# A change to a kernel

A Trainium2 kernel in raw Bass. Each change is traced through the code before it is run; then its result is given, and at the end why.

## The inputs

From the reference program:

~~~python
D_MODEL = 1024
BATCH = 1
SEQ = 256
DEPTH = 2
N_HEADS = 8
N_KV_HEADS = 2
HEAD_DIM = 128
Q_GROUP = N_HEADS // N_KV_HEADS
WINDOW = 128
BLOCK = 128
ROPE_THETA = 500000.0
ROPE_DIM = HEAD_DIM // 4
D_RNN = D_MODEL
N_RNN_BLOCKS = 4
RNN_BLOCK_W = D_RNN // N_RNN_BLOCKS
RNN_CONV_W = 4
RG_C = 8.0
D_FF = 3 * D_MODEL
FFN_CONV_W = 3
D_PLE = 256
LN_EPS = 1e-5
DN_ALPHA = (2 * DEPTH) ** 0.25
DN_BETA = (8 * DEPTH) ** -0.25
Q_WIDTH = N_HEADS * HEAD_DIM
KV_WIDTH = N_KV_HEADS * HEAD_DIM
IN_SIZES = (Q_WIDTH, KV_WIDTH, KV_WIDTH, D_RNN, D_RNN, D_MODEL, D_MODEL)
D_IN = sum(IN_SIZES)
kernel_name = "hybrid_swa_rglru_bidir_encoder"
_drawn_inputs = setup_inputs
def setup_inputs(seed: int = 0) -> dict:
    key = jax.random.key(seed)
    ks = jax.random.split(key, 32)
    f32 = jnp.float32
    L = DEPTH
    def nrm(k, shape, scale):
        return jax.random.normal(k, shape, f32) * scale
    rad = jax.random.uniform(ks[10], (L, 2, D_RNN), f32, 0.9, 0.999)
    return {
        "x": jax.random.normal(ks[0], (BATCH, SEQ, D_MODEL), f32),
        "p": jax.random.normal(ks[1], (DEPTH, BATCH, SEQ, D_PLE), f32),
        "ln_in_g": 1.0 + nrm(ks[2], (D_MODEL,), 0.02),
        "ln_in_b": nrm(ks[3], (D_MODEL,), 0.02),
        "w_in": nrm(ks[4], (L, D_MODEL, D_IN), D_MODEL ** -0.5),
        "attn_sink": nrm(ks[5], (L, N_HEADS), 0.5),
        "rnn_conv_w": nrm(ks[6], (L, 2, RNN_CONV_W, D_RNN), RNN_CONV_W ** -0.5),
        "rnn_conv_b": nrm(ks[7], (L, 2, D_RNN), 0.02),
        "rg_w_a": nrm(ks[8], (L, 2, N_RNN_BLOCKS, RNN_BLOCK_W, RNN_BLOCK_W), RNN_BLOCK_W ** -0.5),
        "rg_b_a": nrm(ks[9], (L, 2, D_RNN), 0.02),
        "rg_w_x": nrm(ks[11], (L, 2, N_RNN_BLOCKS, RNN_BLOCK_W, RNN_BLOCK_W), RNN_BLOCK_W ** -0.5),
        "rg_b_x": nrm(ks[12], (L, 2, D_RNN), 0.02),
        "rg_lambda": jnp.log(rad) - jnp.log1p(-rad),
        "w_proj_attn": nrm(ks[13], (L, Q_WIDTH, D_MODEL), Q_WIDTH ** -0.5),
        "w_proj_rnn": nrm(ks[14], (L, D_RNN, D_MODEL), D_RNN ** -0.5),
        "w_out": nrm(ks[15], (L, D_MODEL, D_MODEL), DN_BETA * D_MODEL ** -0.5),
        "ln1_g": 1.0 + nrm(ks[16], (L, D_MODEL), 0.02),
        "ln1_b": nrm(ks[17], (L, D_MODEL), 0.02),
        "w_up": nrm(ks[18], (L, D_MODEL, 2 * D_FF), D_MODEL ** -0.5),
        "ffn_conv_w": nrm(ks[19], (L, FFN_CONV_W, D_FF), FFN_CONV_W ** -0.5),
        "ffn_conv_b": nrm(ks[20], (L, D_FF), 0.02),
        "w_down": nrm(ks[21], (L, D_FF, D_MODEL), DN_BETA * D_FF ** -0.5),
        "w_ple": nrm(ks[22], (L, D_PLE, D_MODEL), DN_BETA * D_PLE ** -0.5),
        "w_ple_gate": nrm(ks[23], (L, D_MODEL, D_MODEL), D_MODEL ** -0.5),
        "ln2_g": 1.0 + nrm(ks[24], (L, D_MODEL), 0.02),
        "ln2_b": nrm(ks[25], (L, D_MODEL), 0.02),
    }
def setup_inputs(seed=0):
    import zlib
    import numpy as np
    out = dict(_drawn_inputs(seed))
    spreads = {}
    factors = {'ln_in_g': 2.684,
     'attn_sink': 64.0,
     'rnn_conv_b': 5.351,
     'rg_b_a': 41.678,
     'rg_b_x': 31.023,
     'ffn_conv_b': 8.0,
     'ln_in_b': 4.951}
    for name, (base, spread) in spreads.items():
        noise = np.random.default_rng([zlib.crc32(name.encode()), seed]).standard_normal(out[name].shape)
        drawn = base * np.exp(spread * noise) if base else spread * noise
        out[name] = __import__('jax').numpy.asarray(drawn.astype(out[name].dtype))
    for name, factor in factors.items():
        out[name] = (out[name] * factor).astype(out[name].dtype)
    return out
~~~

## The kernel

This version passes the check below. Parts that the changes do not touch are left out, as marked.

~~~python
from contextlib import ExitStack
import numpy as np
import concourse.bass as bass
from concourse import mybir
F32 = mybir.dt.float32
F32R = mybir.dt.float32r
I32 = mybir.dt.int32
ALU = mybir.AluOpType
ACT = mybir.ActivationFunctionType
AX_X = mybir.AxisListType.X
P = 128
DEPTH, SEQ, D = 2, 256, 1024
HEADS, KV_HEADS, HEAD_DIM = 8, 2, 128
GROUP = HEADS // KV_HEADS
# ... lines 15 to 19 left out
TT = SEQ // P
KT = D // P
# ... lines 22 to 25 left out
FF_GROUPS = D_FF // 512
LAST = FF_GROUPS - 1
D_PLE = 256
LN_EPS = 1e-5
ALPHA = float((2 * DEPTH) ** 0.25)
SCALE = float(HEAD_DIM) ** -0.5
# ... lines 32 to 39 left out
UNITS = {
# ... lines 41 to 83 left out
    at = n - ITEM[l, "q0", 0]
# ... lines 85 to 91 left out
HOME, FORMER, LOADED = [], [], []
# ... lines 93 to 123 left out
PRODUCT = {}
for _l in range(DEPTH):
    for _name, _part in in_pe_order(_l):
        PRODUCT[_l, _name, _part] = len(PRODUCT) + 1
# ... lines 128 to 147 left out
for _l in range(DEPTH):
    _units = units_in_pe_order(_l)
    _open = {}
    for _at, (_name, _part) in enumerate(_units):
        if _name not in _open or _part is not None:
            _busy = [pair for name, pair in _open.items() if name != _name and (name, None) in _units[_at:]]
            _pair = min((pair for pair in range(2) if pair not in _busy), key=lambda pair: _touched[pair])
            for _b in range(2):
                _bank = 2 * _pair + _b
                RING[_l, _name, _b if _part is None else (_part, _b)] = (_bank, _uses[_bank])
                _uses[_bank] += 1
            _open[_name] = _pair
        _touched[_open[_name]] = _l * len(_units) + _at
QK_PAIRS = (4, 0, 1, 2, 3)
GROUPS = 2 * RNN_BLOCKS // 2
# ... lines 163 to 168 stand in the diff
PER = dict(
    ln_step=2 * TT * LN_STEPS, ln_norm=4 * TT, x_turned=3 * 4, x_hi=3 * 4, x_ready=3 * 4,
    rope_step=6, qk_turned=5, qk_ready=5,
    scores=ROUNDS, soft_step=6 * ROUNDS, exp_done=5 * ROUNDS, probs=ROUNDS, probs_turned=ROUNDS,
    probs_back=ROUNDS, mixed=ROUNDS, attn_hi=ROUNDS, attn_ready=ROUNDS,
    param_step=16, param_exp=1, conv_base=8, conv_step=48, rin_hi=8, rin_ready=8,
    decay=16, pair_ready=8, m2_done=8, gated=8, root=GROUPS, rg_step=3 * GROUPS, scanned=GROUPS,
    rnn_step=4, yr_gelu=1, rnn_hi=2, rnn_ready=2, merge=4, p_turned=1, p_hi=1, p_ready=1,
    taken=24, gate_base=12, tap_step=36, gelu=12, hidden=12, f_hi=12, f_ready=12, added=2 * TT, ple_step=2,
# ... lines 178 to 183 stand in the diff
            return ctx.enter_context(nc.sbuf_tensor("sb_" + name, shape, dt))
        def sem(name):
            return ctx.enter_context(nc.semaphore(name))
        def again(name, shape, dt, at):
            return nc.alloc_sbuf_tensor_at("sb_" + name, shape, dt, offset=at)
        def sb_at(name, shape, dt=F32):
            at = -(-nc.sbuf_base // 32) * 32
            return sb(name, shape, dt), at
        w_hi = sb("w_hi", [P, W_SLOTS, 2048], F32R)
        w_lo, at = sb_at("w_lo", [P, W_SLOTS, 2048], F32R)
        raw = again("raw", [P, W_SLOTS, 2048], F32, at)
        x_both = sb("x_both", [P, KT, 2, SEQ], F32R)
        x_hi, x_lo = x_both[:, :, 0, :], x_both[:, :, 1, :]
        a_hi = sb("a_hi", [P, KT, SEQ], F32R)
        a_lo = sb("a_lo", [P, KT, SEQ], F32R)
        r_hi = sb("r_hi", [P, KT, SEQ], F32R)
        r_lo, at = sb_at("r_lo", [P, KT, SEQ], F32R)
        r_raw = again("r_raw", [P, KT * SEQ], F32, at)
        h = sb("h", [P, TT, D])
        lnp = sb("lnp", [P, 2, D])
# ... lines 204 to 209 left out
        hb, at = sb_at("hb", [P, KT, SEQ])
# ... lines 211 to 214 left out
        soft = sb("soft", [P, GROUP, SEQ])
        pT = sb("pT", [P, TT, GROUP, P])
        scan_in, at = sb_at("scan_in", [P, 2, 4, SEQ])
# ... lines 218 to 231 left out
        rope_t = [buf.rearrange("p (i t h c) -> p i t h c", i=2, t=TT, h=QK_HEADS)
                  for buf in (soft[:, :, :].rearrange("p i s -> p (i s)")[:, 0:2 * rope_size],
                              pT[:, :, :, :].rearrange("p a g t -> p (a g t)")[:, 0:2 * rope_size])]
        second = [buf.rearrange("p (i d s) -> p i d s", i=2, d=2)
                  for buf in (soft[:, :, :].rearrange("p i s -> p (i s)"),
                              pT[:, :, :, :].rearrange("p a g t -> p (a g t)"))]
# ... lines 238 to 241 left out
        lo_at = [w_lo[:, i] for i in range(W_SLOTS)] + [hb_lo[:, :], whole(r_lo[:, :, :])]
        masks = sb("masks", [P, 2, P])
        ident = sb("ident", [P, P])
# ... lines 245 to 250 stand in the diff
        s_emptied = [sem(f"bank_emptied{i}") for i in range(4)]
        s_split = sem("split")
        s_hi_part = sem("hi_part")
        s_products = sem("products")
        s_ln_step = sem("ln_step")
        s_ln_norm = sem("ln_norm")
        s_x_turned = sem("x_turned")
        s_x_hi = sem("x_hi")
        s_x_ready = sem("x_ready")
# ... lines 260 to 281 left out
        s_root = sem("root")
# ... lines 283 to 297 left out
        s_f_hi = sem("f_hi")
        s_f_ready = sem("f_ready")
        s_added = sem("added")
# ... lines 301 to 307 stand in the diff
        s_ffnp = sem("ffn_params_loaded")
        s_p = sem("p_loaded")
        s_const = sem("constants")
# ... lines 311 to 316 left out
        def value(name, l, count):
            return l * PER[name] + count + BASE.get(name, 0)
# ... lines 319 to 322 left out
        def all_emptied(eng, l, keys):
# ... lines 324 to 327 left out
            for bank, count in latest.items():
                eng.wait_ge(s_emptied[bank], count + 1)
# ... lines 330 to 337 left out
        def _(sp):
            def item_source(n):
                l, name, part = ITEMS[n]
                kind, src, first = UNITS[name]
# ... lines 342 to 352 left out
            def load_item(n):
                former = FORMER[n]
                if former == "state":
                    sp.wait_ge(s_rnn_ready, value("rnn_ready", ITEMS[n][0], 2))
                elif former == "rnn":
                    sp.wait_ge(s_products, PRODUCT[ITEMS[n][0], "pr1", 1])
                elif former is not None:
                    sp.wait_ge(s_products, last_product(former))
                home = HOME[n]
                parts = item_source(n)
                step = item_size(n) // len(parts)
                for i, src in enumerate(parts):
                    dst = raw_at[home][:, i * step:(i + 1) * step].rearrange("p (k n) -> p k n", k=src.shape[1])
                    sp.dma_start(dst, src).then_inc(s_raw[home], 16)
            def load_norm(l, n):
                if n == 0:
                    sp.wait_ge(s_ln_norm, value("ln_norm", l, 0))
# ... lines 370 to 381 stand in the diff
                    for i, signal in enumerate((s_raw_first, s_raw[HOME[0]])):
                        dst = raw_at[HOME[0]][:, 1024 * i:1024 * i + 1024].rearrange("p (k n) -> p k n", k=2)
                        sp.dma_start(dst, item_source(0)[0][:, 2 * i:2 * i + 2]).then_inc(signal, 16)
                    sp.dma_start(h[:, 1, :], a["x"][0, P:SEQ, :]).then_inc(s_h[1], 16)
                else:
                    load_item(head)
                    load_norm(l, 0)
                for n in range(head + 1, head + 3):
                    load_item(n)
                sp.wait_ge(s_rnn_ready, value("rnn_ready", l, 0))
                sp.dma_start(rnnp[:], a["rnnp"][bass.ds(l, 1)].rearrange("a p d k c -> p (a d) k c")
                             ).then_inc(s_small, 16)
# ... lines 394 to 399 stand in the diff
                for n in range(ITEM[l, "gr0", 0], ITEM[l, "wo0", 0]):
                    load_item(n)
                load_norm(l, 1)
                sp.dma_start(p_in, a["p"][bass.ds(l, 1), 0].rearrange("a (t q) c -> q (a t) c", q=P)
                             ).then_inc(s_p, 16)
                for n in range(ITEM[l, "wo0", 0], ITEM[l, f"d{LAST}", 1] + 1):
                    load_item(n)
            sp.wait_ge(s_ln_norm, value("ln_norm", DEPTH, 0))
            sp.dma_start(lnp[:], a["ln"][2 * DEPTH:2 * DEPTH + 1].to_broadcast((P, 2, D))).then_inc(s_lnp, 16)
            for t in range(TT):
                for i, (begin, end) in enumerate(LAST_PIECES):
                    sp.wait_ge(s_last_ready, len(LAST_PIECES) * t + i + 1)
                    sp.dma_start(out[0, t * P:(t + 1) * P, begin:end], h[:, t, begin:end]).then_inc(s_out, 16)
            sp.wait_ge(s_out, 16 * TT * len(LAST_PIECES))
        @block.gpsimd
        def _(pool):
            nc.gpsimd.memset(ident[:], 0.0).then_inc(s_const, 1)
            nc.gpsimd.memset(masks[:], 0.0).then_inc(s_const, 1)
            pool.wait_ge(s_const, 2)
            nc.gpsimd.affine_select(out=ident[:], in_=ident[:], compare_op=ALU.not_equal, fill=1.0, base=0,
                                    pattern=[[-1, P]], channel_multiplier=1).then_inc(s_const, 1)
            nc.gpsimd.affine_select(out=masks[:, 0, :], in_=masks[:, 0, :], compare_op=ALU.is_ge, fill=MASKED,
# ... lines 422 to 427 stand in the diff
                nc.tensor.matmul(dst, lhs[0], rhs[0], start=first, stop=False)
                nc.tensor.matmul(dst, lhs[0], rhs[1], start=False, stop=False)
                return nc.tensor.matmul(dst, lhs[1], rhs[0], start=False, stop=last)
# ... lines 431 to 434 left out
            def token_part(l, name, hh, t, left):
# ... lines 436 to 438 left out
                for k in range(4):
                    kk = 4 * hh + k
                    cols = slice(512 * k, 512 * k + 512)
# ... lines 442 to 504 left out
            def down_part(l, j, hh, t, halves=(0, 1)):
                hi, lo = weights(l, f"d{j}", hh)
                for c in halves:
                    for k in range(2):
                        cols = slice(1024 * k + 512 * c, 1024 * k + 512 * (c + 1))
                        kk = 4 * (j % 2) + 2 * hh + k
# ... lines 511 to 516 left out
            def last_columns(l):
                for i in range(2):
                    key = (l, f"v{LAST}", (0, i))
                    pe.wait_ge(s_emptied[RING[key][0]], read_out(*key))
                    for hh in range(2):
                        hi, lo = weights(l, f"d{LAST}", hh)
                        for k in range(2):
                            at = 1024 * k + 512 + 256 * i
                            kk = 4 * (LAST % 2) + 2 * hh + k
# ... lines 526 to 535 left out
            def last_down_units(l):
                for t in range(TT):
                    for hh in range(2):
                        if t == 0:
                            pe.wait_ge(s_f_ready, value("f_ready", l, 2 * (LAST - 1) + hh + 1))
# ... lines 541 to 545 left out
                    for c in range(2):
# ... lines 547 to 549 left out
                        if (t, c) == (0, 0):
                            pe.wait_ge(s_f_ready, value("f_ready", l, 2 * LAST + 1))
# ... lines 552 to 554 left out
                        if (t, c) == (0, 0):
                            pe.wait_ge(s_f_ready, value("f_ready", l, 2 * LAST + 2))
                        down_part(l, LAST, 1, t, [c]).then_inc(s_products, 1)
                        if (t, c) == (1, 0) and l + 1 < DEPTH:
                            turn_h(l + 1, 0, 0, [1])
            def high_pass(l, name, hh, t, ready, x, ks=range(4)):
                n = ITEM[l, name, hh]
                hi = hi_at[HOME[n]]
                if n == 0 and ks[-1] < 2:
                    pe.wait_ge(s_hi_first, 1)
                else:
                    pe.wait_ge(s_hi_part, n + 1)
# ... lines 567 to 577 stand in the diff
                high_pass(l, name, hh, t, ready, x_hi)
                high_pass(l, name, hh, t, ready, x_lo)
            def low_pass(l, name, hh, t):
                hi, lo = weights(l, name, hh)
                for k in range(4):
                    last = nc.tensor.matmul(bank_of(l, name, t), x_hi[:, 4 * hh + k, t * P:(t + 1) * P],
# ... lines 584 to 602 stand in the diff
                    low_pass(l, name, 0, 0)
                    low_pass(l, name, 0, 1).then_inc(s_products, 1)
                    low_pass(l, name, 1, 0).then_inc(s_products, 1)
                    low_pass(l, name, 1, 1).then_inc(s_products, 1)
            def query_units(l):
                x = (x_hi, x_lo)
                x_ready(l, 1)
                token_part(l, "q0", 0, 0, x)
                x_ready(l, 2)
                token_part(l, "q0", 1, 0, x).then_inc(s_products, 1)
                turn_h(l, 0, 1, [0])
                token_part(l, "q1", 0, 0, x)
                turn_h(l, 0, 1, [1])
                x_ready(l, 3)
                token_part(l, "q0", 0, 1, x).then_inc(s_products, 1)
                x_ready(l, 4)
                token_part(l, "q0", 1, 1, x).then_inc(s_products, 1)
# ... lines 620 to 627 stand in the diff
                last.then_inc(s_x_turned, 1)
            def turn_h(l, norm, t, halves=(0, 1)):
                for c in halves:
                    pe.wait_ge(s_ln_norm, value("ln_norm", l, 2 * (TT * norm + t) + c + 1))
                    turn_rows(h, t, c)
            def x_ready(l, count):
                pe.wait_ge(s_x_ready, value("x_ready", l, count))
# ... lines 635 to 756 left out
        def _(act):
            def split_hi(n):
                home, size = HOME[n], item_size(n)
                act.wait_ge(s_raw[home], LOADED[n])
                at = slice(1024 if n == 0 else 0, size)
                nc.scalar.copy(hi_at[home][:, at], raw_at[home][:, at]).then_inc(s_hi_part, 1)
            def split_first_half():
                act.wait_ge(s_raw_first, 16)
                nc.scalar.copy(hi_at[HOME[0]][:, 0:1024], raw_at[HOME[0]][:, 0:1024]).then_inc(s_hi_first, 1)
            split = [0]
            def split_to(l, name, part, ahead=AHEAD):
                while split[0] <= min(ITEM[l, name, part] + ahead, len(ITEMS) - 1):
                    split_hi(split[0])
                    split[0] += 1
            def x_parts(l, count, banks, scale):
                for i, (t, c) in enumerate(banks):
# ... lines 773 to 778 stand in the diff
                nc.scalar.activation(dst, bank_of(*key), func, scale=scale).then_inc(s_emptied[RING[key][0]], 1)
            def conv_base(l, i):
                direction, b = divmod(i, RNN_BLOCKS)
# ... lines 782 to 786 left out
                for j in range(2):
                    ft = 2 * b + j
                    last = nc.scalar.activation(xc[:, i % 2, j, :], xT[:, ft, :], ACT.Identity,
                                                bias=rnnp[:, direction, ft, 4:5], scale=rnnp[:, direction, ft, 0:1])
                last.then_inc(s_conv_base, 1)
            def conv_hi(l, i):
                direction, b = divmod(i, RNN_BLOCKS)
                act.wait_ge(s_conv_step, value("conv_step", l, 6 * (i + 1)))
                if direction:
                    act.wait_ge(s_products, PRODUCT[l, "rg0", (b, 1)])
                nc.scalar.activation(r_hi[:, 2 * b:2 * b + 2, :], xc[:, i % 2], ACT.Copy,
                                     scale=1.0).then_inc(s_rin_hi, 1)
            def gate_curves(l, i):
# ... lines 800 to 805 left out
                for g, dst in ((0, ta), (1, tx)):
                    key = (l, name, (b, g))
                    act.wait_ge(s_products, PRODUCT[key])
                    for d in range(2):
                        last = nc.scalar.activation(dst[:, i % 2, d, :], bank_of(*key)[:, SEQ * d:SEQ * (d + 1)],
                                                    ACT.Tanh, bias=rnnd[:, g, direction, 2 * b + d:2 * b + d + 1],
                                                    scale=0.5)
# ... lines 813 to 817 left out
                for d in range(2):
                    ft = 2 * b + d
                    last = nc.scalar.activation(decay_a[:, at + d, :], ta[:, i % 2, d, :], ACT.Exp,
                                                bias=coef[:, 1, direction, ft:ft + 1],
                                                scale=coef[:, 1, direction, ft:ft + 1])
                last.then_inc(s_decay, 1)
                for d in range(2):
                    ft = 2 * b + d
                    last = nc.scalar.activation(root_m[:, at + d, :], ta[:, i % 2, d, :], ACT.Tanh,
                                                bias=coef[:, 0, direction, ft:ft + 1],
                                                scale=coef[:, 0, direction, ft:ft + 1])
# ... lines 829 to 831 left out
            def root(l, g):
                act.wait_ge(s_m2_done, value("m2_done", l, 2 * g + 2))
                nc.scalar.activation(root_m[:, :, :], root_m[:, :, :], ACT.Sqrt, scale=0.25).then_inc(s_root, 1)
            def rnn_out(l, c):
                act.wait_ge(s_rnn_step, value("rnn_step", l, 2 * c + 2))
                nc.scalar.activation(r_hi[:, 4 * c:4 * c + 4, :], hf[:, 4 * c:4 * c + 4, :], ACT.Copy,
                                     scale=1.0).then_inc(s_rnn_hi, 1)
            def exponentials(l, r):
                act.wait_ge(s_soft_step, value("soft_step", l, 6 * r + 4))
                for i in range(GROUP):
                    nc.scalar.activation(soft[:, i, :], misc[:, i // 2, SEQ * (i % 2):SEQ * (i % 2 + 1)], ACT.Exp,
                                         bias=sm[:, 1, i:i + 1], scale=SCALE,
# ... lines 844 to 849 left out
            def attn_out(l, r):
                g, b = divmod(r, TT)
                act.wait_ge(s_mixed, value("mixed", l, r + 1))
                nc.scalar.activation(a_hi[:, GROUP * g:GROUP * (g + 1), b * P:(b + 1) * P], misc[:, 2, :].rearrange("p (i t) -> p i t", i=GROUP), ACT.Copy,
                                     scale=1.0).then_inc(s_attn_hi, 1)
# ... lines 855 to 863 left out
            def gate_base(l, j, hh):
# ... lines 865 to 870 left out
                for d in range(2):
                    ft = 4 * j + 2 * hh + d
                    last = nc.scalar.activation(tmp[:, hh + 2 * (j % 2), d, :], half_of("g")[:, hh, d, :], ACT.Identity,
                                                bias=ffnp[:, ft, 3:4], scale=ffnp[:, ft, 1:2])
# ... lines 875 to 879 left out
            def hidden_hi(l, j, hh):
                act.wait_ge(s_hidden, value("hidden", l, 2 * j + hh + 1))
                if j >= 2 and hh == 0:
                    act.wait_ge(s_products, PRODUCT[l, f"d{j - 2}", 1])
                at = 4 * (j % 2) + 2 * hh
                nc.scalar.activation(a_hi[:, at:at + 2, :], tmp[:, hh + 2 * (j % 2)], ACT.Copy,
                                     scale=1.0).then_inc(s_f_hi, 1)
            def qk_copies(l, steps):
                for i in steps:
                    act.wait_ge(s_qk_turned, value("qk_turned", l, i + 1))
                    nc.scalar.copy(qkT[:, 2 * QK_PAIRS[i]:2 * QK_PAIRS[i] + 2, :].rearrange("p k s -> p (k s)"),
                                   misc[:, min(i, 3), :]).then_inc(s_qk_ready, 1)
            def unit_out(l, name):
                for t in range(TT):
# ... lines 894 to 896 left out
                    elif name == "kv":
                        act.wait_ge(s_products, PRODUCT[l, "kv", t])
                        nc.scalar.copy(qk[:, t, HEADS:QK_HEADS, :].rearrange("p h d -> p (h d)"),
                                       bank_of(l, "kv", t)[:, 0:KV_WIDTH])
                        nc.scalar.copy(v[:, t].rearrange("p h d -> p (h d)"),
                                       bank_of(l, "kv", t)[:, KV_WIDTH:2 * KV_WIDTH]).then_inc(
                            s_emptied[RING[l, "kv", t][0]], 1)
                    else:
                        dst, c = (ga if name[:2] == "ga" else gr), int(name[2])
                        out_of(l, name, t, dst[:, t, 512 * c:512 * c + 512], ACT.Tanh, 0.5)
# ... lines 907 to 910 left out
                at = 4 * unit + 2 * hh
                out_of(l, f"yr{unit}", hh, yg[:, at:at + 2, :].rearrange("p k s -> p (k s)"), func)
            def pg_out(l, c, t):
# ... lines 914 to 928 stand in the diff
                split_to(l, "q0", 1)
                unit_out(l, "q0")
                split_to(l, "q1", 0)
# ... lines 932 to 993 left out
                nc.scalar.activation(whole(a_hi[:, 0:2, :]), misc[:, 1, :], ACT.Copy,
                                     scale=1.0).then_inc(s_p_hi, 1)
# ... lines 996 to 1035 left out
            for t in range(TT):
                act.wait_ge(s_last_step, LAST_STEPS * t + 8)
                nc.scalar.activation(mv[:, t, 2:3], mv[:, t, 2:3], ACT.Sqrt).then_inc(s_last_root, 1)
        @block.vector
        def _(dve):
            def split_lo(n):
                home, size = HOME[n], item_size(n)
                dve.wait_ge(s_hi_part, n + 1)
                nc.vector.tensor_tensor(lo_at[home][:, 0:size], raw_at[home][:, 0:size],
                                        hi_at[home][:, 0:size].bitcast(F32), ALU.subtract).then_inc(s_split, 1)
            split = [0]
            def split_to(l, name, part, ahead=AHEAD):
                while split[0] <= min(ITEM[l, name, part] + ahead, len(ITEMS) - 1):
                    split_lo(split[0])
                    split[0] += 1
            def norm_step(l, n, t, k):
                dve.wait_ge(s_ln_step, value("ln_step", l, STATS_DONE[n][t] + k))
            def norm_stats(l, n, t, c):
                nc.vector.bn_stats(st[:, t, c, :], h[:, t, 512 * c:512 * c + 512]).then_inc(s_ln_step, 1)
            def norm_rest(l, n, t):
                norm_step(l, n, t, 0)
                nc.vector.memset(mv[:, t, 6:7], 0.0)
                nc.vector.bn_aggr(mv[:, t, 0:2], st[:, t, 0:2]).then_inc(s_ln_step, 1)
                norm_step(l, n, t, 1)
                mean, var = mv[:, t, 0:1], mv[:, t, 1:2]
                var_eps, nhalf, y, u = (mv[:, t, i:i + 1] for i in range(2, 6))
                nc.vector.tensor_scalar(var_eps, var, LN_EPS, None, ALU.add).then_inc(s_ln_step, 1)
                nc.vector.tensor_scalar(nhalf, var, LN_EPS, -0.5, ALU.add, ALU.mult).then_inc(s_ln_step, 1)
                norm_step(l, n, t, 2)
                nc.vector.tensor_scalar(y.bitcast(I32), var_eps.bitcast(I32), -0.5, RSQRT_MAGIC,
                                        ALU.mult, ALU.add).then_inc(s_ln_step, 1)
                for i in range(3):
                    norm_step(l, n, t, 4 + 2 * i)
                    nc.vector.scalar_tensor_tensor(out=u, in0=y, scalar=y, in1=nhalf, op0=ALU.mult,
                                                   op1=ALU.mult).then_inc(s_ln_step, 1)
                    norm_step(l, n, t, 5 + 2 * i)
# ... lines 1072 to 1081 stand in the diff
                    norm_step(l, n, t, 11 + c)
# ... lines 1083 to 1098 stand in the diff
                if t == 0:
                    dve.wait_ge(s_ple_step, value("ple_step", DEPTH, 0))
                if t == 1:
                    dve.wait_ge(s_products, PRODUCT[DEPTH - 1, f"d{LAST - 1}", 1])
                    at = h[:, 1, 512:1024]
                    nc.vector.tensor_tensor(at, at, misc[:, 3, :], ALU.add).then_inc(s_last_columns, 1)
                for i, (begin, end) in enumerate(LAST_PIECES):
                    done = PRODUCT[DEPTH - 1, f"d{LAST}", (t, begin // 512)]
                    bank = misc[:, 2 * t + begin // 512, begin % 512:begin % 512 + end - begin]
                    if (t, i) == (1, 1):
                        dve.wait_ge(s_last_columns, 1)
                    if t and i:
                        done = done - 2 + i
                        bank = bank_of(DEPTH - 1, f"v{LAST}", (0, i - 1))[:, 0:256]
                    dve.wait_ge(s_products, done)
                    at = h[:, t, begin:end]
                    nc.vector.tensor_tensor(at, at, bank, ALU.add).then_inc(s_last_step, 1)
                    step(2 * i + 1)
                    nc.vector.bn_stats(st[:, t, i, :], at).then_inc(s_last_step, 1)
                step(2 * len(LAST_PIECES))
                nc.vector.bn_aggr(mv[:, t, 0:2], st[:, t, 0:len(LAST_PIECES)]).then_inc(s_last_step, 1)
                step(7)
                mean, var = mv[:, t, 0:1], mv[:, t, 1:2]
                root, nhalf, y, u = (mv[:, t, i:i + 1] for i in range(2, 6))
                nc.vector.tensor_scalar(root, var, LN_EPS, None, ALU.add).then_inc(s_last_step, 1)
                nc.vector.tensor_scalar(nhalf, var, LN_EPS, -0.5, ALU.add, ALU.mult).then_inc(s_last_step, 1)
                dve.wait_ge(s_lnp, 32 * DEPTH + 16)
                def centred(c):
                    at = slice(512 * c, 512 * c + 512)
                    nc.vector.scalar_tensor_tensor(out=h[:, t, at], in0=h[:, t, at], scalar=mean, in1=lnp[:, 0, at],
                                                   op0=ALU.subtract, op1=ALU.mult).then_inc(s_last_step, 1)
                centred(0)
                dve.wait_ge(s_last_root, t + 1)
                nc.vector.reciprocal(y, root).then_inc(s_last_step, 1)
# ... lines 1133 to 1140 left out
                for begin, end in LAST_PIECES:
                    nc.vector.scalar_tensor_tensor(out=h[:, t, begin:end], in0=h[:, t, begin:end], scalar=y,
                                                   in1=lnp[:, 1, begin:end], op0=ALU.mult,
                                                   op1=ALU.add).then_inc(s_last_ready, 1)
            def x_parts(l, count, banks, scale):
                for i, (t, c) in enumerate(banks):
                    dve.wait_ge(s_x_hi, value("x_hi", l, count + i + 1))
                    nc.vector.scalar_tensor_tensor(
                        out=x_lo[:, 4 * c:4 * c + 4, t * P:(t + 1) * P],
                        in0=misc[:, 2 * t + c, :].rearrange("p (k t) -> p k t", k=4), scalar=scale,
                        in1=x_hi[:, 4 * c:4 * c + 4, t * P:(t + 1) * P].bitcast(F32),
                        op0=ALU.mult, op1=ALU.subtract).then_inc(s_x_ready, 1)
# ... lines 1153 to 1194 left out
            def softmax_max(l, r):
# ... lines 1196 to 1200 left out
                nc.vector.tensor_tensor(other, other, mask, ALU.add).then_inc(s_soft_step, 1)
# ... lines 1202 to 1210 left out
                nc.vector.tensor_tensor(sm[:, 2, :], sm[:, 1, :], sink[:, heads], ALU.add).then_inc(s_soft_step, 1)
            def softmax_norm(l, r):
                dve.wait_ge(s_exp_done, value("exp_done", l, 5 * r + 5))
                nc.vector.tensor_tensor(sm[:, 5, :], sm[:, 3, :], sm[:, 4, :], ALU.add).then_inc(s_soft_step, 1)
                dve.wait_ge(s_soft_step, value("soft_step", l, 6 * r + 5))
                nc.vector.reciprocal(sm[:, 5, :], sm[:, 5, :]).then_inc(s_soft_step, 1)
# ... lines 1217 to 1220 left out
            def attn_out(l, r):
# ... lines 1222 to 1224 left out
                nc.vector.tensor_tensor(a_lo[at], misc[:, 2, :].rearrange("p (i t) -> p i t", i=GROUP), a_hi[at].bitcast(F32),
                                        ALU.subtract).then_inc(s_attn_ready, 1)
            def conv(l, i):
                direction, b = divmod(i, RNN_BLOCKS)
                dve.wait_ge(s_conv_base, value("conv_base", l, i + 1))
                for k in range(1, CONV_W):
                    for j in range(2):
# ... lines 1232 to 1234 left out
                        to, frm = (slice(k, SEQ), slice(0, SEQ - k)) if direction == 0 else \
                            (slice(0, SEQ - k), slice(k, SEQ))
                        nc.vector.scalar_tensor_tensor(
                            out=xc[:, i % 2, j, to], in0=xT[:, ft, frm], scalar=rnnp[:, direction, ft, k:k + 1],
                            in1=xc[:, i % 2, j, to], op0=ALU.mult, op1=ALU.add).then_inc(s_conv_step, 1)
            def conv_lo(l, i):
                b = i % RNN_BLOCKS
                dve.wait_ge(s_rin_hi, value("rin_hi", l, i + 1))
                nc.vector.tensor_tensor(r_lo[:, 2 * b:2 * b + 2, :], xc[:, i % 2], r_hi[:, 2 * b:2 * b + 2, :].bitcast(F32),
                                        ALU.subtract).then_inc(s_rin_ready, 1)
            def gate_input(l, i):
# ... lines 1246 to 1251 stand in the diff
                at = 2 * (b % 2)
                dve.wait_ge(s_pair_ready, value("pair_ready", l, i + 1))
                nc.vector.scalar_tensor_tensor(out=root_m[:, at:at + 2, :], in0=ta[:, i % 2], scalar=1.0,
                                               in1=root_m[:, at:at + 2, :], op0=ALU.add,
                                               op1=ALU.mult).then_inc(s_m2_done, 1)
            def scan(l, g):
# ... lines 1258 to 1260 left out
                dve.wait_ge(s_root, value("root", l, g + 1))
# ... lines 1262 to 1270 left out
                nc.vector.tensor_tensor_scan(flat, decays, flat, 0.0, ALU.mult, ALU.add).then_inc(s_scanned, 1)
            def rnn_out(l, c):
                at = slice(4 * c, 4 * c + 4)
                dve.wait_ge(s_scanned, value("scanned", l, 3 + c))
                nc.vector.tensor_tensor(hf[:, at, :], hf[:, at, :], hb[:, at, :], ALU.add).then_inc(s_rnn_step, 1)
# ... lines 1276 to 1281 left out
            def rnn_lo(l, c):
                at = slice(4 * c, 4 * c + 4)
                dve.wait_ge(s_rnn_hi, value("rnn_hi", l, c + 1))
                nc.vector.tensor_tensor(r_lo[:, at, :], hf[:, at, :], r_hi[:, at, :].bitcast(F32),
                                        ALU.subtract).then_inc(s_rnn_ready, 1)
            def gated_projection(l, name, gate, c, t):
                key = (l, name, t)
                dve.wait_ge(s_products, PRODUCT[key])
# ... lines 1290 to 1292 left out
            def merge_second(l, j, unit, hh):
# ... lines 1294 to 1296 left out
                for d in range(2):
                    key = (l, name, (hh, d))
                    nc.vector.tensor_tensor(both[:, d, :], both[:, d, :], bank_of(*key)[:, 0:SEQ], ALU.add).then_inc(
# ... lines 1300 to 1304 left out
            def outer_taps(l, j, hh):
# ... lines 1306 to 1308 left out
                for d in range(2):
                    ft = 4 * j + 2 * hh + d
                    nc.vector.scalar_tensor_tensor(
                        out=c[:, d, 1:SEQ], in0=gate[:, d, 0:SEQ - 1], scalar=ffnp[:, ft, 0:1],
                        in1=c[:, d, 1:SEQ], op0=ALU.mult, op1=ALU.add).then_inc(s_tap_step, 1)
# ... lines 1314 to 1325 left out
            def hidden_lo(l, j, hh):
                dve.wait_ge(s_f_hi, value("f_hi", l, 2 * j + hh + 1))
                at = slice(4 * (j % 2) + 2 * hh, 4 * (j % 2) + 2 * hh + 2)
                nc.vector.tensor_tensor(a_lo[:, at, :], tmp[:, hh + 2 * (j % 2)], a_hi[:, at, :].bitcast(F32),
                                        ALU.subtract).then_inc(s_f_ready, 1)
            def out_proj(l, c, t):
                key = (l, f"wo{c}", t)
                dve.wait_ge(s_products, PRODUCT[key])
                at = h[:, t, 512 * c:512 * c + 512]
                nc.vector.scalar_tensor_tensor(out=at, in0=at, scalar=ALPHA, in1=bank_of(*key), op0=ALU.mult,
                                               op1=ALU.add).then_inc(s_emptied[RING[key][0]], 1)
            for begin, count in ((s_ln_norm, 1), (s_rnn_ready, 1), (s_f_ready, 1),
                                 (s_gated, 1), (s_m2_done, 1), (s_scanned, 1), *((s, 1) for s in s_emptied)):
# ... lines 1339 to 1357 stand in the diff
                split_to(l, "q1", 1)
                split_to(l, "xr0", 0)
                conv(l, 0)
# ... lines 1361 to 1369 left out
                for i, name in enumerate(WITH_BLOCK[1:], 1):
# ... lines 1371 to 1476 left out
    both = np.stack([np.cos(ang), np.sin(ang)]).astype(np.float32)
# ... lines 1478 to 1505 left out
~~~

## The check

Each version is built for the chip and then run in the instruction-level simulator with its race detector on. The run must end, and the outputs must be finite and agree with the reference within bounds. A version can fail by a data race, a semaphore race, a deadlock, NaN or inf, wrong values, a read of memory that it has not written, or a refusal by the build. The simulator fills memory that was never written with NaN and refuses most reads of bytes that still belong to an earlier tile. The race detector takes semaphore waits and drains, with what follows from them, as order. Queue order serves between TensorE's matmuls and transposes, except in the row-tile case below; on another engine it does not order a compute instruction's write after an earlier compute instruction's read, whatever the distance. It also counts as data races, when nothing orders them, two engines on one PSUM bank and 32-partition quadrant, reads included; two matmuls from different row tiles of one tiling mode into one bank and quadrant; and two Pool instructions in which different Q7 cores both read or both write the same 16 partitions, the cores being counted from each operand's start partition. A wait on an engine's compute instruction covers its earlier compute instructions. Most reads of SBUF or PSUM bytes last written under another tensor's name are refused, padding included.

## Change 1, to the kernel above

~~~diff
--- before.py
+++ after.py
@@ -163,6 +163,7 @@
 ROUNDS = KV_HEADS * TT
 LAST_PIECES = ((0, 512), (512, 768), (768, 1024))
 LAST_STEPS = 14
+FIRST_STEPS = 8
 LN_REST = 12
 LN_STEPS = 2 + LN_REST
 STATS_DONE = ((2, LN_STEPS + 2), (2 * LN_STEPS + 2, 3 * LN_STEPS + 2))
@@ -178,6 +179,7 @@
 )
 BASE = {name: 1 for name in ["p_turned", "ln_norm", "rnn_ready", "f_ready", "gated", "m2_done", "scanned",
                              "ple_step"]}
+BASE["ln_step"] = -2 * LN_STEPS
 def hybrid_encoder(nc, a, out):
     with ExitStack() as ctx:
         def sb(name, shape, dt=F32):
@@ -245,6 +247,9 @@
         st = sb("st", [P, TT, 4, 6])
         mv = sb("mv", [P, TT, 8])
         sm = sb("sm", [P, 6, GROUP])
+        first_rows = soft[0:2 * KT, 0, 0:P]
+        first_cols = sb("first_cols", [P, 2 * KT])
+        first_x = pT[:, :, :, :].rearrange("p a g t -> p (a g t)")[:, 0:512]
         ring = ctx.enter_context(nc.psum_tensor("ring", [P, 4, 512], F32))
         misc = ctx.enter_context(nc.psum_tensor("misc", [P, 4, 512], F32))
         s_raw = [sem(f"raw_loaded{i}") for i in range(HOMES)]
@@ -301,7 +306,14 @@
         s_ple_step = sem("ple_step")
         s_h = [sem(f"h_loaded{t}") for t in range(TT)]
         s_lnp = sem("lnp_loaded")
-        s_lnp_left = sem("first_lnp_left_loaded")
+        s_first_rows = sem("first_rows_loaded")
+        s_rows_turned = sem("first_rows_turned")
+        s_first_cols = sem("first_cols_ready")
+        s_first_step = sem("first_norm_step")
+        s_first_root = sem("first_norm_root")
+        s_first_hi = sem("first_x_hi")
+        s_first_scaled = sem("first_x_scaled")
+        s_h_scaled = sem("first_h_scaled")
         s_raw_first = sem("first_raw_half_loaded")
         s_hi_first = sem("first_hi_half")
         s_small = sem("rnn_params_loaded")
@@ -370,12 +382,8 @@
                 else:
                     sp.wait_ge(s_rnn_ready, value("rnn_ready", l, 2))
                 sp.dma_start(lnp[:], a["ln"][bass.ds(2 * l + n, 1)].to_broadcast((P, 2, D))).then_inc(s_lnp, 16)
-            def load_first_norm(c, signal):
-                at = slice(512 * c, 512 * c + 512)
-                sp.dma_start(lnp[:, :, at], a["ln"][0:1, :, at].to_broadcast((P, 2, 512))).then_inc(signal, 16)
             sp.dma_start(h[:, 0, :], a["x"][0, 0:P, :]).then_inc(s_h[0], 16)
-            load_first_norm(0, s_lnp_left)
-            load_first_norm(1, s_lnp)
+            sp.dma_start(first_rows, a["ln"][0:1].rearrange("a i (k p) -> (a i k) p", p=P)).then_inc(s_first_rows, 16)
             for l in range(DEPTH):
                 head = ITEM[l, "q0", 0]
                 if l == 0:
@@ -394,6 +402,8 @@
                 sp.dma_start(sink[:], a["attn_sink"][bass.ds(l, 1)].to_broadcast((P, HEADS))).then_inc(s_small, 16)
                 for n in range(head + 3, ITEM[l, "gr0", 0]):
                     load_item(n)
+                    if (l, n) == (0, head + 3):
+                        load_norm(l, 0)
                 sp.wait_ge(s_f_ready, value("f_ready", l, 0))
                 sp.dma_start(ffnp[:], a["ffnp"][bass.ds(l, 1)].rearrange("a p k c -> p (a k) c")
                              ).then_inc(s_ffnp, 16)
@@ -422,6 +432,13 @@
                                     base=0, pattern=[[-1, P]], channel_multiplier=1).then_inc(s_const, 1)
             nc.gpsimd.affine_select(out=masks[:, 1, :], in_=masks[:, 1, :], compare_op=ALU.is_ge, fill=MASKED,
                                     base=0, pattern=[[1, P]], channel_multiplier=-1).then_inc(s_const, 1)
+            pool.wait_ge(s_lnp, 16)
+            pool.wait_ge(s_x_turned, value("x_turned", 0, 2 * TT))
+            for t in range(TT):
+                nc.gpsimd.tensor_tensor(h[:, t, :], h[:, t, :], lnp[:, 0, :], ALU.mult).then_inc(s_h_scaled, 1)
+            for t in range(TT):
+                pool.wait_ge(s_h_scaled, TT)
+                nc.gpsimd.tensor_tensor(h[:, t, :], h[:, t, :], lnp[:, 1, :], ALU.add).then_inc(s_h_scaled, 1)
         @block.tensor
         def _(pe):
             def three(dst, lhs, rhs, first, last):
@@ -567,11 +584,13 @@
                 first = hh == 0 and x is x_hi and ks[0] == 0
                 if first:
                     pe.wait_ge(s_emptied[RING[l, name, t][0]], free(l, name, t))
-                if x is x_hi:
-                    pe.wait_ge(s_x_hi, value("x_hi", l, ready))
-                else:
+                if x is x_lo:
                     x_ready(l, ready)
                 for k in ks:
+                    if x is x_hi and k < 3:
+                        pe.wait_ge(s_first_hi, 3 * (ready - 1) + k + 1)
+                    elif x is x_hi:
+                        pe.wait_ge(s_x_hi, value("x_hi", l, ready))
                     nc.tensor.matmul(bank_of(l, name, t), x[:, 4 * hh + k, t * P:(t + 1) * P],
                                      hi[:, 512 * k:512 * k + 512], start=first and k == ks[0], stop=False)
             def high_passes(l, name, hh, t, ready):
@@ -584,19 +603,19 @@
                                             lo[:, 512 * k:512 * k + 512], start=False, stop=hh == 1 and k == 3)
                 return last
             def first_query_units(l):
-                turn_h(l, 0, 0, [0])
+                pe.wait_ge(s_first_rows, 16)
+                turn(misc[:, 3, 0:2 * KT], first_rows, 2 * KT).then_inc(s_rows_turned, 1)
+                turn_h(l, 0, 0)
                 high_pass(l, "q0", 0, 0, 1, x_hi, range(0, 2))
-                turn_h(l, 0, 0, [1])
-                high_pass(l, "q0", 0, 0, 1, x_lo, range(0, 2))
                 high_pass(l, "q0", 0, 0, 1, x_hi, range(2, 4))
-                high_pass(l, "q0", 0, 0, 1, x_lo, range(2, 4))
+                high_pass(l, "q0", 0, 0, 1, x_lo)
                 high_passes(l, "q0", 1, 0, 2)
-                turn_h(l, 0, 1, [0])
+                pe.wait_ge(s_first_cols, 1)
+                turn_h(l, 0, 1)
+                high_passes(l, "q0", 0, 1, 3)
                 high_passes(l, "q1", 0, 0, 1)
-                turn_h(l, 0, 1, [1])
-                high_passes(l, "q0", 0, 1, 3)
+                high_passes(l, "q0", 1, 1, 4)
                 high_passes(l, "q1", 0, 1, 3)
-                high_passes(l, "q0", 1, 1, 4)
                 for t in range(TT):
                     high_passes(l, "q1", 1, t, 2 + 2 * t)
                 for name in ("q0", "q1"):
@@ -620,8 +639,8 @@
                 token_part(l, "q1", 0, 1, x).then_inc(s_products, 1)
                 for t in range(TT):
                     token_part(l, "q1", 1, t, x).then_inc(s_products, 1)
-            def turn(dst, src):
-                return nc.tensor.transpose(dst, src, ident[:])
+            def turn(dst, src, rows=P):
+                return nc.tensor.transpose(dst, src, ident[0:rows, 0:rows])
             def turn_rows(src, t, c):
                 for k in range(4):
                     last = turn(misc[:, 2 * t + c, k * P:(k + 1) * P], src[:, t, (4 * c + k) * P:(4 * c + k + 1) * P])
@@ -773,6 +792,17 @@
                     act.wait_ge(s_x_turned, value("x_turned", l, count + i + 1))
                     nc.scalar.activation(x_hi[:, 4 * c:4 * c + 4, t * P:(t + 1) * P], misc[:, 2 * t + c, :].rearrange("p (k t) -> p k t", k=4), ACT.Copy,
                                          scale=scale).then_inc(s_x_hi, 1)
+            def first_root(t):
+                act.wait_ge(s_first_step, FIRST_STEPS * t + 4)
+                nc.scalar.activation(mv[:, t, 2:3], mv[:, t, 2:3], ACT.Sqrt).then_inc(s_first_root, 1)
+            def first_x_parts(count, banks):
+                for i, (t, c) in enumerate(banks):
+                    act.wait_ge(s_x_turned, value("x_turned", 0, count + i + 1))
+                    for k in range(4):
+                        kk = 4 * c + k
+                        nc.scalar.activation(x_hi[:, kk, t * P:(t + 1) * P], misc[:, 2 * t + c, k * P:(k + 1) * P],
+                                             ACT.Identity, bias=first_cols[:, KT + kk:KT + kk + 1],
+                                             scale=first_cols[:, kk:kk + 1]).then_inc(s_first_hi if k < 3 else s_x_hi, 1)
             def out_of(l, name, part, dst, func, scale=1.0):
                 key = (l, name, part)
                 act.wait_ge(s_products, PRODUCT[l, name, part])
@@ -914,15 +944,22 @@
                 out_of(l, f"pg{c}", t, gr[:, t, 512 * c:512 * c + 512], ACT.Tanh, 0.5)
             for l in range(DEPTH):
                 if l == 0:
+                    act.wait_ge(s_rows_turned, 1)
+                    nc.scalar.copy(first_cols[:], misc[:, 3, 0:2 * KT]).then_inc(s_first_cols, 1)
+                    first_root(0)
                     split_first_half()
-                x_parts(l, 0, [(0, 0)], 1.0)
-                if l == 0:
                     split_to(l, "q0", 0, 0)
-                x_parts(l, 1, [(0, 1)], 1.0)
-                if l == 0:
+                    act.wait_ge(s_first_cols, 1)
+                    first_x_parts(0, [(0, 0), (0, 1)])
+                    split_to(l, "q0", 1, 0)
+                    first_root(1)
+                    first_x_parts(2, [(1, 0), (1, 1)])
                     split_to(l, "q1", 0, 0)
-                x_parts(l, 2, [(1, 0)], 1.0)
-                x_parts(l, 3, [(1, 1)], 1.0)
+                else:
+                    x_parts(l, 0, [(0, 0)], 1.0)
+                    x_parts(l, 1, [(0, 1)], 1.0)
+                    x_parts(l, 2, [(1, 0)], 1.0)
+                    x_parts(l, 3, [(1, 1)], 1.0)
                 if l == 0:
                     split_to(l, "q1", 1, 0)
                     act.dma_start(rope[:], a["rope"]).then_inc(s_rope, 16)
@@ -1072,10 +1109,7 @@
                     nc.vector.scalar_tensor_tensor(out=y, in0=u, scalar=1.5, in1=y, op0=ALU.add,
                                                    op1=ALU.mult).then_inc(s_ln_step, 1)
                 for c in range(2):
-                    if (l, n, t, c) == (0, 0, 0, 0):
-                        dve.wait_ge(s_lnp_left, 16)
-                    else:
-                        dve.wait_ge(s_lnp, 32 * l + 16 * n + 16)
+                    dve.wait_ge(s_lnp, 32 * l + 16 * n + 16)
                     at = slice(512 * c, 512 * c + 512)
                     nc.vector.scalar_tensor_tensor(out=h[:, t, at], in0=h[:, t, at], scalar=mean, in1=lnp[:, 0, at],
                                                    op0=ALU.subtract, op1=ALU.mult).then_inc(s_ln_step, 1)
@@ -1083,16 +1117,54 @@
                     nc.vector.scalar_tensor_tensor(out=h[:, t, at], in0=h[:, t, at], scalar=y, in1=lnp[:, 1, at],
                                                    op0=ALU.mult, op1=ALU.add).then_inc(s_ln_norm, 1)
             def add_ffn(l, t, c):
-                if c == 0:
-                    dve.wait_ge(s_h[t], 16)
-                if l:
-                    if (t, c) == (0, 0):
-                        dve.wait_ge(s_ple_step, value("ple_step", l, 0))
-                    dve.wait_ge(s_products, PRODUCT[l - 1, f"d{LAST}", (t, c)])
+                if (t, c) == (0, 0):
+                    dve.wait_ge(s_ple_step, value("ple_step", l, 0))
+                dve.wait_ge(s_products, PRODUCT[l - 1, f"d{LAST}", (t, c)])
+                at = h[:, t, 512 * c:512 * c + 512]
+                nc.vector.tensor_tensor(at, at, misc[:, 2 * t + c, :], ALU.add).then_inc(s_added, 1)
+                dve.wait_ge(s_added, value("added", l - 1, 2 * t + c + 1))
+                norm_stats(l, 0, t, c)
+            def first_norm(t):
+                def step(k):
+                    dve.wait_ge(s_first_step, FIRST_STEPS * t + k)
+                dve.wait_ge(s_h[t], 16)
+                for c in range(2):
+                    nc.vector.bn_stats(st[:, t, c, :], h[:, t, 512 * c:512 * c + 512]).then_inc(s_first_step, 1)
+                step(2)
+                nc.vector.bn_aggr(mv[:, t, 0:2], st[:, t, 0:2]).then_inc(s_first_step, 1)
+                step(3)
+                mean, var = mv[:, t, 0:1], mv[:, t, 1:2]
+                root, nhalf, y, u = (mv[:, t, i:i + 1] for i in range(2, 6))
+                nc.vector.tensor_scalar(root, var, LN_EPS, None, ALU.add).then_inc(s_first_step, 1)
+                nc.vector.tensor_scalar(nhalf, var, LN_EPS, -0.5, ALU.add, ALU.mult).then_inc(s_first_step, 1)
+                dve.wait_ge(s_first_root, t + 1)
+                nc.vector.reciprocal(y, root).then_inc(s_first_step, 1)
+                step(6)
+                nc.vector.scalar_tensor_tensor(out=u, in0=y, scalar=y, in1=nhalf, op0=ALU.mult,
+                                               op1=ALU.mult).then_inc(s_first_step, 1)
+                step(7)
+                nc.vector.scalar_tensor_tensor(out=y, in0=u, scalar=1.5, in1=y, op0=ALU.add,
+                                               op1=ALU.mult).then_inc(s_first_step, 1)
+                step(8)
+                for c in range(2):
                     at = h[:, t, 512 * c:512 * c + 512]
-                    nc.vector.tensor_tensor(at, at, misc[:, 2 * t + c, :], ALU.add).then_inc(s_added, 1)
-                    dve.wait_ge(s_added, value("added", l - 1, 2 * t + c + 1))
-                norm_stats(l, 0, t, c)
+                    nc.vector.tensor_scalar(at, at, mean, y, ALU.subtract, ALU.mult).then_inc(s_ln_norm, 1)
+            def first_x_parts(count, banks):
+                dve.wait_ge(s_first_cols, 1)
+                for i, (t, c) in enumerate(banks):
+                    dve.wait_ge(s_x_turned, value("x_turned", 0, count + i + 1))
+                    if count + i:
+                        dve.wait_ge(s_x_ready, value("x_ready", 0, count + i))
+                    for k in range(4):
+                        kk = 4 * c + k
+                        nc.vector.tensor_scalar(first_x[:, k * P:(k + 1) * P], misc[:, 2 * t + c, k * P:(k + 1) * P],
+                                                first_cols[:, kk:kk + 1], first_cols[:, KT + kk:KT + kk + 1],
+                                                ALU.mult, ALU.add).then_inc(s_first_scaled, 1)
+                    dve.wait_ge(s_first_scaled, 4 * (count + i + 1))
+                    dve.wait_ge(s_x_hi, value("x_hi", 0, count + i + 1))
+                    nc.vector.tensor_tensor(
+                        x_lo[:, 4 * c:4 * c + 4, t * P:(t + 1) * P], first_x.rearrange("p (k t) -> p k t", k=4),
+                        x_hi[:, 4 * c:4 * c + 4, t * P:(t + 1) * P].bitcast(F32), ALU.subtract).then_inc(s_x_ready, 1)
             def last_norm(t):
                 def step(k):
                     dve.wait_ge(s_last_step, LAST_STEPS * t + k)
@@ -1246,6 +1318,8 @@
                 direction, b = divmod(i, RNN_BLOCKS)
                 state = hb if direction else hf
                 gate_x = (l, f"rg{direction}", (b, 1))
+                if (l, i) == (0, 0):
+                    dve.wait_ge(s_h_scaled, 2 * TT)
                 dve.wait_ge(s_emptied[RING[gate_x][0]], read_out(*gate_x))
                 nc.vector.scalar_tensor_tensor(out=state[:, 2 * b:2 * b + 2, :], in0=tx[:, i % 2], scalar=1.0,
                                                in1=xc[:, i % 2], op0=ALU.add, op1=ALU.mult).then_inc(s_gated, 1)
@@ -1339,19 +1413,21 @@
                 dve.sem_inc(begin, count)
             dve.sem_inc(s_ple_step, 1)
             for l in range(DEPTH):
-                add_ffn(l, 0, 0)
-                add_ffn(l, 0, 1)
-                norm_rest(l, 0, 0)
                 if l == 0:
-                    x_parts(l, 0, [(0, 0), (0, 1)], 1.0)
-                    add_ffn(l, 1, 0)
+                    first_norm(0)
+                    first_x_parts(0, [(0, 0), (0, 1)])
+                    first_norm(1)
+                    first_x_parts(2, [(1, 0), (1, 1)])
                 else:
+                    add_ffn(l, 0, 0)
+                    add_ffn(l, 0, 1)
+                    norm_rest(l, 0, 0)
                     x_parts(l, 0, [(0, 0)], 1.0)
                     add_ffn(l, 1, 0)
                     x_parts(l, 1, [(0, 1)], 1.0)
-                add_ffn(l, 1, 1)
-                norm_rest(l, 0, 1)
-                x_parts(l, 2, [(1, 0), (1, 1)], 1.0)
+                    add_ffn(l, 1, 1)
+                    norm_rest(l, 0, 1)
+                    x_parts(l, 2, [(1, 0), (1, 1)], 1.0)
                 split_to(l, "q0", 1)
                 params(l)
                 split_to(l, "q1", 0)
~~~

### Trace

1. The diff, hunk by hunk.
- Constants: `FIRST_STEPS = 8`, and `BASE["ln_step"] = -2 * LN_STEPS`, which is -28.
- Buffers: `first_rows` views `soft` (16 partitions by 128), `first_x` views `pT` (512 floats), `first_cols` is new, [128, 16].
- Semaphores: `s_lnp_left` goes and eight new ones come.
- SP: the two half loads of `lnp` become a load of `first_rows`, and `load_norm(0, 0)` follows item head+3.
- Pool: four `tensor_tensor` on `h` with `lnp`, counted by `s_h_scaled`.
- PE: `high_pass` waits per k on `s_first_hi`. `first_query_units` turns the rows into `misc[:, 3, 0:16]` and is reordered. `turn` takes a row count.
- ACT: `first_root` and `first_x_parts` are added, and the layer 0 order changes.
- DVE: `norm_rest` loses its left-half wait, `add_ffn` serves layer 1 only, and `first_norm` and `first_x_parts` are new. `gate_input` gains a wait on `s_h_scaled`.

2. Does the `ln_step` base fit? `LN_STEPS` is 14, so `STATS_DONE` is ((2, 16), (30, 44)). Layer 0 no longer counts its first norm. Layer 0, norm 1, t=0 waits for 30 - 28 = 2, which is its two `bn_stats`. Layer 1, norm 0 waits for 56 + 2 - 28 = 30, which is 28 from layer 0 plus 2. The counts match.

3. `lnp` loads. There are four `load_norm` and one final load, 80 in all, equal to `32 * DEPTH + 16`. The wait inside `load_norm(0, 0)` is `value("ln_norm", 0, 0)` = 1, met by `dve.sem_inc`. Could `load_norm(0, 1)` overwrite `lnp` under Pool? It waits for `s_rnn_ready` at value 2. DVE raises that only after `gate_input(0, 0)`, which waits for `s_h_scaled` at 4. All four Pool instructions are finished by then.

4. Rows and columns. The source rearranged to `(a i k) p` gives 2 * 8 = 16 rows of 128, gains first, then biases. SP writes, PE waits with `pe.wait_ge(s_first_rows, 16)` and transposes [16, 128] with `ident[0:16, 0:16]` into [128, 16]. ACT waits for `s_rows_turned` and copies to `first_cols`. PE writes bank 3 again in `turn_h(l, 0, 1)` only after `pe.wait_ge(s_first_cols, 1)`. Shapes are legal, and the bytes of `soft` are written and read under `soft`. The new SBUF space is 64 bytes per partition.

5. `first_norm(t)`, t=0. Two `bn_stats` reach 2, `bn_aggr` 3, `root` 4, `nhalf` 5. ACT waits for `FIRST_STEPS * t + 4` = 4 and takes the root of `mv[:, 0, 2:3]`. DVE waits for `s_first_root` at 1, and the reciprocal reaches 6. `u` waits for 6 and reaches 7, `y` waits for 7 and reaches 8, and the application to `h` waits for 8. For t=1 the numbers are 12 for the root and 16 at the end. Each read and in-place write has a completed predecessor. The value is the Newton-refined reciprocal root.

6. PE trips. `turn_h(l, 0, 0)` fills banks 0 and 1 after `s_ln_norm` 2 and 3. `high_pass` with ready 1 waits for `s_first_hi` 1, 2, 3 for k = 0, 1, 2 and for `s_x_hi` 1 for k = 3. A middle trip with ready 3 waits for 7, 8, 9. The last, ready 4, waits for 10, 11, 12, and ACT makes 3 * 4 = 12. The split range (2, 4) is not `first`, so the bank is started once. Each of the other three banks starts in its own hh=0 pass, so the reordering keeps the sums.

7. Can the new order hang? ACT does root 0, splits item 0, makes parts of banks 0 and 1, splits item 1, takes root 1, then makes banks 2 and 3 and splits item 2. PE turns both halves of t=1 before it needs item 2, so ACT's banks 2 and 3 are fed. DVE reaches `first_norm(1)` after ACT's banks 0 and 1, and ACT reaches root 1 after splitting item 1, whose load is already queued. No cycle shows. `FORMER` of item 3 is in left-out lines, but no product of the first units needs `lnp` any longer.

8. Pool on `h`. It waits for `s_x_turned` at 4, after PE's reads, and through PE's `s_ln_norm` waits after DVE's writes. The additions wait for `s_h_scaled` at 2, both multiplications. All operands are in SBUF and start at partition 0. Printed reads of `h` by `out_proj` come after the wait in `gate_input`. These accesses are ordered.

9. Who reads the turned banks? The earlier DVE `x_parts` first ran `dve.wait_ge(s_x_hi, ...)` and only then read `misc`, so ACT's read of the bank was over. The new `first_x_parts` on DVE waits for `s_first_cols` 1 and `s_x_turned` 1, then at once issues
`nc.vector.tensor_scalar(first_x[:, k * P:(k + 1) * P], misc[:, 2 * t + c, k * P:(k + 1) * P], ...)`.
ACT waits for `s_x_turned` 1 too and then issues `nc.scalar.activation(x_hi[:, kk, ...], misc[:, 2 * t + c, k * P:(k + 1) * P], ...)`. For (0, 0) both read bank 0 in all four quadrants.

10. Does another line order the two? DVE's `dve.wait_ge(s_x_hi, value("x_hi", 0, count + i + 1))` stands after the four `tensor_scalar`, before the subtraction. In the other direction ACT waits for neither `s_first_scaled` nor `s_x_ready`. For (0, 1), DVE has `s_x_hi` at 1, which covers ACT's bank 0 only. ACT's bank 1 reads stay open against DVE's. For (1, 1) DVE holds `s_x_hi` at 3 and reads bank 3 while ACT may read bank 3. Every trip leaves the pair unordered. The Trainium skill's PSUM page says that two engines on one bank and quadrant collide even when both only read, and that colliding readers mostly get wrong data. The check counts this as a data race.

11. Remaining accesses. `first_x` is rewritten only after `s_x_ready` at count + i, so its previous reader is done. `first_cols` is read by both engines from SBUF after `s_first_cols`. The two pointer scalars in each `tensor_scalar` are both fp32. Nothing here comes before step 9.

12. The one fault found is the PSUM read-against-read on banks 0 to 3 between ACT and DVE. No schedule orders it, and it is met in layer 0 at the first turned bank. Both engines are released by the same increment, apart from earlier work on ACT. No build refusal or hang shows ahead of it. The forecast is that the race detector stops the run with a bank conflict on `misc`.

Verdict before the run: it fails with a data race (chance of passing: 4 in 100).

### Result

The version failed with a data race.

~~~text
PsumBankConflict: PSUM bank conflict (core 0): Activation READ(misc) and the earlier DVE READ(misc) both use PSUM bank 4, partitions 0-31, and nothing orders them: the earlier instruction is DVE instruction #14 and engine Activation is only synchronized with DVE instructions through #9.
Prior Instruction I-7591 : DVE TensorScalarPtr out=[dt.float32@sb_pT_set+384:[[1024, 128], [1, 128]]] in=[dt.float32@misc_set+384:[[2048, 128], [1, 128]], dt.float32@sb_first_cols_set+3:[[16, 128], [1, 1]], dt.float32@sb_first_cols_set+11:[[16, 128], [1, 1]]] op0=AluOpType.mult reverse0=False op1=AluOpType.add reverse1=False apply_transpose=False is_tensor_scalar_addr=False is_scalar_tensor_tensor=False is_tensor_tensor_scan=False negate_second_output=False  update:S[first_x_scaled]++1
Current Instruction I-6166 : ACT Activation wait:S[x_turned]>=1 out=[dt.float32r@sb_x_both_set:[[4096, 128], [1, 128]]] in=[dt.float32@misc_set:[[2048, 128], [1, 128]], dt.float32@sb_first_cols_set+8:[[16, 128], [1, 1]], dt.float32@sb_first_cols_set:[[16, 128], [1, 1]], 0] func=ActivationFunctionType.Identity  update:S[first_x_hi]++1
~~~

## Trying a fix

Steps 9 and 10 found it: PSUM bank 4 is `misc[:, 0]`, DVE #14 the `kk` = 3 `tensor_scalar`, and DVE #9 the normalization behind `x_turned` 1. DVE needs `s_x_hi` at `count + i + 1` before its reads; an ACT wait on DVE would order them too, but delay `x_hi`.

~~~diff
--- before.py
+++ after.py
@@ -1154,4 +1154,5 @@
                 for i, (t, c) in enumerate(banks):
                     dve.wait_ge(s_x_turned, value("x_turned", 0, count + i + 1))
+                    dve.wait_ge(s_x_hi, value("x_hi", 0, count + i + 1))
                     if count + i:
                         dve.wait_ge(s_x_ready, value("x_ready", 0, count + i))
@@ -1162,5 +1163,4 @@
                                                 ALU.mult, ALU.add).then_inc(s_first_scaled, 1)
                     dve.wait_ge(s_first_scaled, 4 * (count + i + 1))
-                    dve.wait_ge(s_x_hi, value("x_hi", 0, count + i + 1))
                     nc.vector.tensor_tensor(
                         x_lo[:, 4 * c:4 * c + 4, t * P:(t + 1) * P], first_x.rearrange("p (k t) -> p k t", k=4),
~~~

ACT raises `s_x_hi` at its fourth read of each bank, which covers the first three, so DVE's four reads follow on all of banks 0 to 3. ACT's first two banks need nothing from DVE beyond `first_norm(0)`, and its root 1 is fed after DVE finishes them, so no cycle arises. No count changes. What remains is a second fault in left-out lines, such as the item that `load_norm(0, 0)` now follows, or a later user of `soft` or `pT`. Chance of passing: 82 in 100.

The patched version passed the check.

The pass confirms that ordering DVE behind ACT on each `misc` bank clears the message and that the check finds no second fault; the patched version was not run on a chip. It cures the fault. It gives up the overlap of the two engines' reads of one bank. The `s_x_turned` wait left in front is now implied by `s_x_hi` and is redundant. No other printed place needs mending.

## Why change 1 failed

The rule is that two engines on one PSUM bank and quadrant conflict, reads included. It comes from the check and from the Trainium skill's PSUM page. Before the change, DVE's `x_parts` waited for `s_x_hi` before it touched `misc`, and that protected these reads.

That page reports error 1004 and mostly wrong data for colliding reads, so a chip would be harmed if the streams overlap; not run.

The trace in hindsight. The forecast was right, and steps 9 and 10 decided it. The message confirms the pair for (0, 0); the same gap at the other three banks follows from the code, not run in the failing form.

One number is false. Step 3 says that `load_norm(0, 1)` waits for `s_rnn_ready` at value 2. `BASE` gives `rnn_ready` 1, so `value("rnn_ready", 0, 2)` is 3. The conclusion of step 3 stands, since DVE reaches that value only after `gate_input(0, 0)`.

The pass of the patched version settles, for the check, what steps 2 to 8 and 11 conclude: counts, `first_cols`, Pool on `h` and the absence of a hang. Step 7 rested partly on the left-out `FORMER` lines, and step 8 on printed reads of `h` only.

To carry over. When a change makes a second engine read a PSUM bank directly, check that waits order its accesses, in one direction or the other, against every access of the other engine to the same bank and quadrant, since two reads of one bank and quadrant also collide.
